# Input projection: regrouped seven-product block multiply, with spilled first products, staged left-hand sums, deeper weight prefetch and moved hooks

A Trainium2 kernel in Tile, reviewed for correctness before it was run.

## The reference

~~~python
import math
import jax, jax.numpy as jnp
from jax import lax
import numpy as np
D_MODEL = 1024
BATCH = 1
SEQ = 1024
DEPTH = 1
PLE_DIM = 256
GRID_W = 64
H_DIFF = 4
DH_DIFF = 64
DV_DIFF = 2 * DH_DIFF
H_NA = 8
DH_NA = 64
WIN_R = 8
WIN_C = 16
N_BUCKETS = 32
MAX_DIST = 128
Q_BLOCK = 128
W_A = H_DIFF * DV_DIFF
W_B = H_NA * DH_NA
D_MIX = W_A + W_B
SPLITS = (
    2 * H_DIFF * DH_DIFF,
    2 * H_DIFF * DH_DIFF,
    W_A,
    W_A,
    W_B,
    W_B,
    W_B,
    W_B,
)
D_IN = sum(SPLITS)
EPS = 1e-6
NEG = -1e30
kernel_name = "hybrid_diffattn_natten_encoder_layer"
def rms_norm(x, g):
    xf = x.astype(jnp.float32)
    y = xf * lax.rsqrt(jnp.mean(xf * xf, axis=-1, keepdims=True) + EPS)
    return (y * g.astype(jnp.float32)).astype(x.dtype)
def t5_bucket(rel):
    half = N_BUCKETS // 2
    max_exact = half // 2
    ret = jnp.where(rel > 0, half, 0)
    n = jnp.abs(rel)
    nf = jnp.maximum(n, 1).astype(jnp.float32)
    large = max_exact + (jnp.log(nf / max_exact) / math.log(MAX_DIST / max_exact)
                         * (half - max_exact)).astype(jnp.int32)
    large = jnp.minimum(large, half - 1)
    return ret + jnp.where(n < max_exact, n, large)
def diff_attention(q1, q2, k1, k2, v, lam, t5_bias):
    B, H, S, dh = q1.shape
    nb = S // Q_BLOCK
    scale = dh ** -0.5
    q1b = q1.reshape(B, H, nb, Q_BLOCK, dh).transpose(2, 0, 1, 3, 4)
    q2b = q2.reshape(B, H, nb, Q_BLOCK, dh).transpose(2, 0, 1, 3, 4)
    kpos = jnp.arange(S)
    def block(args):
        qa, qc, start = args
        qpos = start + jnp.arange(Q_BLOCK)
        bias = t5_bias[t5_bucket(kpos[None, :] - qpos[:, None])]
        bias = bias.transpose(2, 0, 1).astype(jnp.float32)[None]
        s1 = jnp.einsum('bhqd,bhkd->bhqk', qa, k1).astype(jnp.float32) * scale + bias
        s2 = jnp.einsum('bhqd,bhkd->bhqk', qc, k2).astype(jnp.float32) * scale + bias
        a = jax.nn.softmax(s1, axis=-1) - lam * jax.nn.softmax(s2, axis=-1)
        return jnp.einsum('bhqk,bhkd->bhqd', a.astype(v.dtype), v)
    out = lax.map(block, (q1b, q2b, jnp.arange(nb) * Q_BLOCK))
    return out.transpose(1, 2, 0, 3, 4).reshape(B, H, S, v.shape[-1])
def neighbourhood_attention(q, k, v, rpb):
    B, S, H, d = q.shape
    R = S // GRID_W
    kr = min(WIN_R, R)
    to_grid = lambda t: t.reshape(B, R, GRID_W, H, d).transpose(0, 3, 1, 2, 4)
    qg, kgrid, vgrid = to_grid(q), to_grid(k), to_grid(v)
    rows = jnp.arange(R)
    rs = jnp.clip(rows - kr // 2, 0, R - kr)
    rows_idx = rs[:, None] + jnp.arange(kr)
    kg = kgrid[:, :, rows_idx]
    vg = vgrid[:, :, rows_idx]
    cols = jnp.arange(GRID_W)
    cs = jnp.clip(cols - WIN_C // 2, 0, GRID_W - WIN_C)
    valid = (cols[None, :] >= cs[:, None]) & (cols[None, :] < cs[:, None] + WIN_C)
    dr = rows_idx - rows[:, None] + (WIN_R - 1)
    dc = jnp.clip(cols[None, :] - cols[:, None], -(WIN_C - 1), WIN_C - 1) + (WIN_C - 1)
    bias = rpb[:, dr][..., dc]
    bias = bias.transpose(0, 1, 3, 2, 4).astype(jnp.float32)
    s = jnp.einsum('bhrcd,bhrikd->bhrcik', qg, kg).astype(jnp.float32) * (d ** -0.5) + bias[None]
    s = jnp.where(valid[:, None, :], s, NEG)
    pr = jax.nn.softmax(s.reshape(B, H, R, GRID_W, kr * GRID_W), axis=-1)
    pr = pr.reshape(B, H, R, GRID_W, kr, GRID_W)
    o = jnp.einsum('bhrcik,bhrikd->bhrcd', pr.astype(v.dtype), vg)
    return o.transpose(0, 2, 3, 1, 4).reshape(B, S, H * d)
def setup_inputs(seed: int = 0) -> dict:
    key = jax.random.key(seed)
    ks = jax.random.split(key, 20)
    nrm = lambda k, shape, s: jax.random.normal(k, shape, jnp.float32) * s
    return {
        "x": nrm(ks[0], (BATCH, SEQ, D_MODEL), 1.0),
        "p": nrm(ks[1], (DEPTH, BATCH, SEQ, PLE_DIM), 1.0),
        "norm_g": 1.0 + nrm(ks[2], (DEPTH, D_MODEL), 0.02),
        "w_in": nrm(ks[3], (DEPTH, D_MODEL, D_IN), D_MODEL ** -0.5),
        "w_out": nrm(ks[4], (DEPTH, D_MIX, D_MODEL), D_MIX ** -0.5),
        "q_norm_a": 1.0 + nrm(ks[5], (DEPTH, DH_DIFF), 0.02),
        "k_norm_a": 1.0 + nrm(ks[6], (DEPTH, DH_DIFF), 0.02),
        "lam_q1": nrm(ks[7], (DEPTH, DH_DIFF), 0.1),
        "lam_k1": nrm(ks[8], (DEPTH, DH_DIFF), 0.1),
        "lam_q2": nrm(ks[9], (DEPTH, DH_DIFF), 0.1),
        "lam_k2": nrm(ks[10], (DEPTH, DH_DIFF), 0.1),
        "subln_g": 1.0 + nrm(ks[11], (DEPTH, DV_DIFF), 0.02),
        "t5_bias": nrm(ks[12], (N_BUCKETS, H_DIFF), 0.5),
        "q_norm_b": 1.0 + nrm(ks[13], (DEPTH, DH_NA), 0.02),
        "k_norm_b": 1.0 + nrm(ks[14], (DEPTH, DH_NA), 0.02),
        "na_rpb": nrm(ks[15], (DEPTH, H_NA, 2 * WIN_R - 1, 2 * WIN_C - 1), 0.5),
        "w_ple_gate": nrm(ks[16], (DEPTH, D_MODEL, D_MODEL), D_MODEL ** -0.5),
        "w_ple_proj": nrm(ks[17], (DEPTH, PLE_DIM, D_MODEL), 0.5 * PLE_DIM ** -0.5),
    }
def reference(x, p, norm_g, w_in, w_out, q_norm_a, k_norm_a, lam_q1, lam_k1,
              lam_q2, lam_k2, subln_g, t5_bias, q_norm_b, k_norm_b, na_rpb,
              w_ple_gate, w_ple_proj):
    B, S, _ = x.shape
    cuts = list(np.cumsum(SPLITS)[:-1])
    for i in range(DEPTH):
        xn = rms_norm(x, norm_g[i])
        proj = jnp.einsum('bsd,de->bse', xn, w_in[i])
        qa, ka, va, za, qb, kb, vb, zb = jnp.split(proj, cuts, axis=-1)
        qa = rms_norm(qa.reshape(B, S, H_DIFF, 2, DH_DIFF), q_norm_a[i])
        ka = rms_norm(ka.reshape(B, S, H_DIFF, 2, DH_DIFF), k_norm_a[i])
        q1 = qa[..., 0, :].transpose(0, 2, 1, 3)
        q2 = qa[..., 1, :].transpose(0, 2, 1, 3)
        k1 = ka[..., 0, :].transpose(0, 2, 1, 3)
        k2 = ka[..., 1, :].transpose(0, 2, 1, 3)
        va_h = va.reshape(B, S, H_DIFF, DV_DIFF).transpose(0, 2, 1, 3)
        lam_init = 0.8 - 0.6 * math.exp(-0.3 * i)
        lam = (jnp.exp(jnp.sum(lam_q1[i].astype(jnp.float32) * lam_k1[i].astype(jnp.float32)))
               - jnp.exp(jnp.sum(lam_q2[i].astype(jnp.float32) * lam_k2[i].astype(jnp.float32)))
               + lam_init)
        oa = diff_attention(q1, q2, k1, k2, va_h, lam, t5_bias)
        oa = rms_norm(oa, subln_g[i]) * (1.0 - lam_init)
        ya = oa.transpose(0, 2, 1, 3).reshape(B, S, W_A) * jax.nn.silu(za)
        qb = rms_norm(qb.reshape(B, S, H_NA, DH_NA), q_norm_b[i])
        kb = rms_norm(kb.reshape(B, S, H_NA, DH_NA), k_norm_b[i])
        vb = vb.reshape(B, S, H_NA, DH_NA)
        yb = neighbourhood_attention(qb, kb, vb, na_rpb[i]) * jax.nn.silu(zb)
        y = jnp.einsum('bse,ed->bsd', jnp.concatenate([ya, yb], axis=-1), w_out[i])
        x = x + y
        gate = jax.nn.sigmoid(jnp.einsum('bsd,de->bse', x, w_ple_gate[i]))
        x = x + gate * jnp.einsum('bsp,pd->bsd', p[i], w_ple_proj[i])
    return x
_first_inputs = setup_inputs
def setup_inputs(seed=0):
    import zlib
    import numpy as np
    out = dict(_first_inputs(seed))
    spreads = {}
    factors = {'norm_g': 4.095,
     'q_norm_a': 8.0,
     'k_norm_a': 8.0,
     'lam_q1': 3.225,
     'lam_k1': 5.011,
     'lam_q2': 8.0,
     'lam_k2': 8.0,
     'subln_g': 8.0,
     'q_norm_b': 8.0,
     'k_norm_b': 8.0}
    for name, (base, spread) in spreads.items():
        noise = np.random.default_rng([zlib.crc32(name.encode()), seed]).standard_normal(out[name].shape)
        drawn = base * np.exp(spread * noise) if base else spread * noise
        out[name] = __import__('jax').numpy.asarray(drawn.astype(out[name].dtype))
    for name, factor in factors.items():
        out[name] = (out[name] * factor).astype(out[name].dtype)
    return out
_narrow_inputs = setup_inputs
def setup_inputs(seed=0):
    out = dict(_narrow_inputs(seed))
    wider = {'lam_q1': 12.0,
     'lam_k1': 12.0,
     'lam_q2': 3.03,
     'lam_k2': 4.59,
     'subln_g': 3.49,
     'w_ple_gate': 4.11}
    for name, times in wider.items():
        mean = out[name].mean()
        out[name] = (mean + times * (out[name] - mean)).astype(out[name].dtype)
    return out
_drawn_inputs = setup_inputs
def setup_inputs(seed=0):
    import zlib
    import numpy as np
    out = dict(_drawn_inputs(seed))
    spreads = {}
    factors = {}
    for name, (base, spread) in spreads.items():
        noise = np.random.default_rng([zlib.crc32(name.encode()), seed]).standard_normal(out[name].shape)
        drawn = base * np.exp(spread * noise) if base else spread * noise
        out[name] = __import__('jax').numpy.asarray(drawn.astype(out[name].dtype))
    for name, factor in factors.items():
        out[name] = (out[name] * factor).astype(out[name].dtype)
    return out
~~~

## The kernel before

This version passed the check below.

Parts that the change does not touch are left out, as marked.

~~~python
from contextlib import ExitStack
import concourse.bass as bass
import concourse.tile as tile
from concourse import mybir
from concourse._compat import with_exitstack
F32 = mybir.dt.float32
F32R = mybir.dt.float32r
I32 = mybir.dt.int32
AF = mybir.ActivationFunctionType
OP = mybir.AluOpType
DRAM = bass.MemoryType.DRAM
PSUM = bass.MemoryType.PSUM
P = 128
D = 1024
S = 1024
D_IN = 4096
EPS = 1e-6
LAM_INIT = 0.8 - 0.6 * 1.0
BIG = 3.0e38
NB2 = 11
COL = dict(qa=0, ka=512, va=1024, za=1536, qb=2048, kb=2560, vb=3072, zb=3584)
COL0 = (0, 8, 24, 40)
WID = (24, 32, 32, 24)
OSC = 2.0 ** -40
FMAX_SC = 2.0 ** 48 * (1.0 - 2.0 ** -24)
# ... lines 26 to 30 left out
def layer_kernel(ctx, tc, x, p, ngr, w_in, w_out, gains, lamv, t5p, rpbp, w_gate, w_ple,
                 onehot, pen, sel, out):
    nc = tc.nc
    sb = ctx.enter_context(tc.tile_pool(name="sb", bufs=1))
    psp = ctx.enter_context(tc.tile_pool(name="psp", bufs=1, space=PSUM))
    dr = ctx.enter_context(tc.tile_pool(name="dr", bufs=1, space=DRAM))
# ... lines 37 to 41 left out
    def T8(shape, dt=F32, n="t8"):
        return sb.tile(shape, dt, name=nm(n), tag="b8", bufs=16)
    def T4(shape, dt=F32, n="t4"):
        return sb.tile(shape, dt, name=nm(n), tag="b4", bufs=8)
    def TA(shape, dt=F32, n="ta"):
        return sb.tile(shape, dt, name=nm(n), tag="a4", bufs=6)
    def T2(shape, dt=F32, n="t2"):
        return sb.tile(shape, dt, name=nm(n), tag="b2", bufs=NB2)
    def T15(shape, dt=F32, n="t15"):
        return sb.tile(shape, dt, name=nm(n), tag="b2", bufs=NB2)
    def TS(shape, dt=F32, n="ts"):
        return sb.tile(shape, dt, name=nm(n), tag="sm", bufs=16)
    def T16(shape, dt=F32, n="t16"):
        return sb.tile(shape, dt, name=nm(n), tag="s16", bufs=5)
    def TN(shape, dt=F32, n="tn"):
        return sb.tile(shape, dt, name=nm(n), tag="nz", bufs=10)
    def CT(shape, dt=F32, n="c"):
        n = nm(n)
        return sb.tile(shape, dt, name=n, tag=n, bufs=1)
    def PS(shape, n="ps"):
        return psp.tile(shape, F32, name=nm(n), tag="ps", bufs=4)
    def PS2(shape, n="ps2"):
        return psp.tile(shape, F32, name=nm(n), tag="ps2", bufs=2)
    def DT(shape, dt=F32, n="d"):
        n = nm(n)
        return dr.tile(shape, dt, name=n, tag=n, bufs=1)
    def raw(a):
        return a.bitcast(F32) if a.dtype == F32R else a
    def ld(o, i):
        return nc.sync.dma_start(raw(o), raw(i))
    def st(o, i):
        return nc.sync.dma_start(raw(o), raw(i))
    def stp(o, i):
        return nc.gpsimd.dma_start(raw(o), raw(i))
    cast = nc.gpsimd.dma_start
    mm = nc.tensor.matmul
    act = nc.scalar.activation
    V = nc.vector
    G = nc.gpsimd
    pt_ = T8([P, 8, 256], n="p")
    wpr = T8([P, 2, D], n="wpr")
    wpv = w_ple.rearrange("(k q) d -> q k d", q=P)
    xts = {}
    def load_p(i):
        ld(pt_[:, 2 * i:2 * i + 2], p[i * 256:i * 256 + 256, :].rearrange("(t q) d -> q t d", q=P))
    def load_x(i):
        xt = T8([P, 2, D], n="x")
        for u in range(2):
            t = 2 * i + u
            ld(xt[:, u], x[t * P:(t + 1) * P, :])
            xts[t] = xt[:, u]
    load_p(0)
    for c in range(2):
        for k in range(2):
            ld(wpr[:, k, c * 512:c * 512 + 512], wpv[:, k, c * 512:c * 512 + 512])
    load_x(0)
    ngb = T8([P, D], n="ngb")
    ld(ngb, ap_of(ngr, 0, [[0, P], [1, D]]))
    gv = CT([P, 5], n="gv")
    ld(gv, gains)
    jp = T15([P, P], I32, "jp")
    G.iota(jp, pattern=[[1, P]], base=0, channel_multiplier=-1)
    idn = CT([P, P], n="idn")
    V.tensor_scalar(idn, jp, 0.0, None, op0=OP.is_equal)
    nhalf = CT([P, 16], n="nhalf")
    V.memset(nhalf, -0.5)
    ones = CT([P, 1], n="ones")
    V.memset(ones, 1.0)
    PAIRS = (("kb", "vb"), ("qb", "ka"), ("va", "qa"))
    ORDER = (("P1", "P2", "P6", "P7", "P4", "P5", "P3"),) * 2 + (("P1", "P2", "P6", "P5", "P3", "P7", "P4"),)
    LEFT = dict(P1="A11", P2="A12", P6="S2", P5="S1", P3="S4", P7="S3", P4="A22")
    RIGHT = {
        "P1": ((1, 0, 0),),
        "P2": ((1, 1, 0),),
        "P6": ((1, 1, 1), (-1, 0, 1), (1, 0, 0)),
        "P5": ((1, 0, 1), (-1, 0, 0)),
        "P3": ((1, 1, 1),),
        "P7": ((1, 1, 1), (-1, 0, 1)),
        "P4": ((1, 1, 0), (-1, 1, 1), (1, 0, 1), (-1, 0, 0)),
    }
    chunks = [(pi, pr_, k) for pi in range(3) for pr_ in ORDER[pi] for k in range(4)]
    steps = [(pi, pr_, h) for pi in range(3) for pr_ in ORDER[pi] for h in range(2)]
    raws = {}
    wts = {}
    t3 = {}
    SHARED = (0, 1)
    def w_load(j):
        if j >= len(chunks):
            return
        pi, pr_, k = chunks[j]
        terms = RIGHT[pr_]
        if pi in SHARED:
            terms = {"P7": (), "P4": ((1, 1, 0), (-1, 0, 0))}.get(pr_, terms)
        ts = []
        for sg, rh, ch in terms:
            r = T2([P, 512], n="wraw")
            c, r0 = COL[PAIRS[pi][ch]], rh * 512 + k * P
            ld(r, w_in[r0:r0 + P, c:c + 512])
            ts.append((sg, r))
        raws[j] = ts
    def w_sum(j):
        if j >= len(chunks):
            return
        pi, pr_, k = chunks[j]
        ts = raws[j]
        if pi in SHARED and pr_ == "P7":
            raws[j] = t3[pi, k]
            return
        if pi in SHARED and pr_ == "P4":
            ts.insert(1, (-1, t3.pop((pi, k))))
        if pi in SHARED and pr_ == "P6":
            (_, r), (_, o), (_, q) = ts
            G.tensor_tensor(r, r, o, op=OP.subtract)
            t3[pi, k] = r
            G.tensor_tensor(q, q, r, op=OP.add)
            raws[j] = q
            return
        r = ts[0][1]
        for sg, o in ts[1:]:
            G.tensor_tensor(r, r, o, op=OP.add if sg > 0 else OP.subtract)
        raws[j] = r
    def w_split(j):
        if j >= len(chunks):
            return
        r = raws.pop(j)
        w = T4([P, 2, 512], F32R, n="w")
        wts[chunks[j]] = w
        act(w[:, 0], r, AF.Copy)
        V.tensor_tensor(w[:, 1], r, w.bitcast(F32)[:, 0], op=OP.subtract)
    psb = {}
    def step_mm(i, k0, k1):
        pi, pr_, h = steps[i]
        new = pr_ in ("P1", "P6", ORDER[pi][3], ORDER[pi][5])
        if new and k0 == 0:
            psb[h] = PS2([P, 2, 512], "ips")
        cont = not new
        lh, ll = XA[LEFT[pr_]]
        for k in range(k0, k1):
            w = wts[pi, pr_, k]
            for u in range(2):
                a = (2 * h + u) * P
                ps = psb[h][:, u]
                mm(ps, lh[:, k, a:a + P], w[:, 0], start=(new and k == 0), stop=False, skip_group_check=cont)
                mm(ps, lh[:, k, a:a + P], w[:, 1], start=False, stop=False, skip_group_check=cont)
                mm(ps, ll[:, k, a:a + P], w[:, 0], start=False, stop=(k == 3), skip_group_check=cont)
    U = {}
    def step_evac(i):
        pi, pr_, h = steps[i]
        ps = psb[h]
        hs = slice(2 * h, 2 * h + 2)
        if pr_ == "P1":
            if h == 0:
                U[0] = T8([P, 4, 512], n="U2")
            act(U[0][:, hs], ps, AF.Copy)
            return None
        if pr_ == "P6":
            V.tensor_tensor(U[0][:, hs], ps, U[0][:, hs], op=OP.add)
            return None
        if pr_ == ORDER[pi][3]:
            if h == 0:
                U[1] = T8([P, 4, 512], n="U3")
            V.tensor_tensor(U[1][:, hs], ps, U[0][:, hs], op=OP.add)
            return None
        c = TA([P, 2, 512], n="C")
        if pr_ == "P2":
            act(c, ps, AF.Copy)
        else:
            V.tensor_tensor(c, ps, U[pr_ == ORDER[pi][5]][:, hs], op=OP.add)
        ch = {"P2": 0, "P4": 0}.get(pr_, 1)
        half = 0 if pr_ in ("P2", "P3") else 1
        if pr_ == ORDER[pi][5]:
            ch, half = 1, 1
        return PAIRS[pi][ch], 4 * half + 2 * h, c
    wph = T8([P, 2, D], F32R, n="wph")
    wpl = T8([P, 2, D], F32R, n="wpl")
    def split_ple(c):
        cs = slice(c * 512, c * 512 + 512)
        for k in range(2):
            act(wph[:, k, cs], wpr[:, k, cs], AF.Copy)
            (G if c else V).tensor_tensor(wpl[:, k, cs], wpr[:, k, cs], wph.bitcast(F32)[:, k, cs], op=OP.subtract)
    def warm(n):
        ps = PS([P, P], "warm")
        for i in range(n):
            mm(ps, idn, idn, start=True, stop=True)
    ppd = [DT([P, D], n="ppd") for _ in range(8)]
    phl = {}
    po = {}
    pst = []
    def ple_t(t):
        tp = PS([P, 2, P], "tp")
        for k in range(2):
            nc.tensor.transpose(tp[:, k], pt_[:, t, k * P:(k + 1) * P], idn)
        h = T15([P, 2, P], F32R, "ph")
        l = T15([P, 2, P], F32R, "pl")
        act(h, tp, AF.Copy)
        V.tensor_tensor(l, tp, h.bitcast(F32), op=OP.subtract)
        phl[t] = (h, l)
    def ple_mm(t, c0=0, c1=2):
# ... lines 240 to 243 left out
        for c in range(c0, c1):
            cs = slice(c * 512, c * 512 + 512)
            ps = PS([P, 512], "pps")
            for i, (a, w) in enumerate(((h, wph), (l, wph), (h, wpl))):
                for k in range(2):
                    mm(ps, a[:, k], w[:, k, cs], start=(i + k == 0), stop=(i + k == 3))
            if c == 0:
                act(o[:, cs], ps, AF.Copy, scale=0.5)
            else:
                V.tensor_scalar(o[:, cs], ps, 0.5, None, op0=OP.mult)
        if c1 == 2:
            pst.append(lambda: st(ppd[t], o))
    def ple_st():
        while pst:
            pst.pop(0)()
    XA = {}
    a21d = DT([P, 2, 4, 512], F32R, n="a21")
    def x_tiles(*names):
        for n in names:
            XA[n] = (T8([P, 4, 512], F32R, n="xh"), T8([P, 4, 512], F32R, n="xl"))
    def xq(kc, hf):
        return XA["A%d%d" % (hf + 1, kc // 4 + 1)]
    def xh(kc, a, b):
        return xq(kc, a // 512)[0][:, kc % 4, a % 512:a % 512 + b - a]
# ... lines 268 to 270 left out
    def x_norm(t):
        xt = xts.pop(t)
        ss = TS([P, 1], n="xss")
        hat = TA([P, D], n="xhat")
        act(hat, xt, AF.Square, accum_out=ss)
        ms = TS([P, 1], n="xms")
        V.tensor_scalar(ms, ss, 1.0 / D, EPS, op0=OP.mult, op1=OP.add)
        rs = TS([P, 1], n="xrs")
        G.tensor_tensor(rs, ms, nhalf[:, 0:1], op=OP.pow)
        V.scalar_tensor_tensor(hat, xt, rs, ngb, op0=OP.mult, op1=OP.mult)
        xhats[t] = hat
    def split(n, ts, src, low):
        h, l = XA[n]
        act(h[:, :, ts], src, AF.Copy)
        low.tensor_tensor(l[:, :, ts], src, h.bitcast(F32)[:, :, ts], op=OP.subtract)
    def x_trans(t):
        hat = xhats.pop(t)
        u = t % 4
        ts = slice(u * P, u * P + P)
        pt = [PS([P, 4, P], "xtp") for _ in range(2)]
        for b in range(2):
            for k in range(4):
                kc = 4 * b + k
                nc.tensor.transpose(pt[b][:, k], hat[:, kc * P:(kc + 1) * P], idn)
        if t < 4:
            split("A11", ts, pt[0], V)
            split("A12", ts, pt[1], V)
            return
        if "tmp" not in XA:
            XA["tmp"] = T8([P, 4, 4, P], n="stmp")
        a21, s1, s2, s4 = [XA["tmp"][:, j] for j in range(4)]
        act(a21, pt[0], AF.Copy)
        sp = TA([P, 2, 4, P], F32R, n="a21s")
        act(sp[:, 0], pt[0], AF.Copy)
        V.tensor_tensor(s1, pt[1], a21, op=OP.add)
        split("A22", ts, pt[1], V)
        f = lambda n, i: XA[n][i].bitcast(F32)[:, :, ts]
        G.tensor_tensor(s2, s1, f("A11", 0), op=OP.subtract)
        G.tensor_tensor(s2, s2, f("A11", 1), op=OP.subtract)
        split("S2", ts, s2, V)
        split("S1", ts, s1, V)
        G.tensor_tensor(s4, f("A12", 0), s2, op=OP.subtract)
        G.tensor_tensor(s4, s4, f("A12", 1), op=OP.add)
        split("S4", ts, s4, V)
        V.tensor_tensor(sp[:, 1], a21, sp.bitcast(F32)[:, 0], op=OP.subtract)
        pst.append(lambda: st(a21d[:, :, :, ts], sp))
        G.tensor_tensor(a21, f("A11", 0), a21, op=OP.subtract)
        G.tensor_tensor(a21, a21, f("A11", 1), op=OP.add)
        split("S3", ts, a21, V)
    def x_reload():
        XA["A21"] = (T8([P, 4, 512], F32R, n="xh"), T8([P, 4, 512], F32R, n="xl"))
        for i in range(2):
            ld(XA["A21"][i], a21d[:, i])
    qkd = {n: (DT([4, P, S], F32R, n=n + "h"), DT([4, P, S], F32R, n=n + "l")) for n in ("qa", "ka", "qb", "kb")}
    vad = (DT([S, 512], F32R, n="vah"), DT([S, 512], F32R, n="val"))
    vbd = DT([S, 512], n="vb")
    gk = CT([P, 2], n="gk")
    g64 = lambda v: v.rearrange("p u (g d) -> p (u g) d", d=64)
    def qk_norm1(ps):
        ss = T16([P, 16], n="qss")
        for u in range(2):
            sq = T2([P, 512], n="sq")
            act(sq, ps[:, u], AF.Square)
            V.tensor_reduce(ss[:, 8 * u:8 * u + 8], sq.rearrange("p (g d) -> p g d", d=64), op=OP.add,
                            axis=mybir.AxisListType.X)
        ms = T16([P, 16], n="qms")
        V.tensor_scalar(ms, ss, 1.0 / 64, EPS, op0=OP.mult, op1=OP.add)
        rs = T16([P, 16], n="qrs")
        G.tensor_tensor(rs, ms, nhalf, op=OP.pow)
        return ps, rs
    def qk_norm2(ps, rs):
        V.tensor_tensor(g64(ps), g64(ps), rs[:, :, None].to_broadcast([P, 16, 64]), op=OP.mult)
    def qk_trans(n, t0, qn, us=(0, 1)):
        if us[0] == 0:
            qst[0] = TA([P, 4, 256], F32R, "sth"), TA([P, 4, 256], F32R, "stl")
        sh, sl = qst[0]
        for u in us:
# ... lines 348 to 350 left out
            if n == "qb":
                i0 = lambda r: tp.rearrange("p g (r j c) -> p g r j c", r=2, j=4)[:, :, r]
                sel_ = lambda s, r: s.rearrange("p g (j r c) -> p g j r c", j=4, r=4)[:, :, :, 2 * u + r]
                for r in range(2):
                    act(sel_(sh, r), i0(r), AF.Copy)
                for r in range(2):
                    V.tensor_tensor(sel_(sl, r), i0(r), sel_(sh.bitcast(F32), r), op=OP.subtract)
            else:
                cs = slice(u * P, u * P + P)
                if n[0] == "k":
                    sc = gk[:, 0:1] if n == "ka" else gk[:, 1:2]
                    act(sh[:, :, cs], tp, AF.Copy, scale=sc)
                    V.scalar_tensor_tensor(sl[:, :, cs], tp, sc, sh.bitcast(F32)[:, :, cs],
                                           op0=OP.mult, op1=OP.subtract)
                else:
                    act(sh[:, :, cs], tp, AF.Copy)
                    low = lambda cs=cs, tp=tp: V.tensor_tensor(sl[:, :, cs], tp, sh.bitcast(F32)[:, :, cs],
                                                               op=OP.subtract)
                    if len(us) == 1:
                        zl.append(low)
                    else:
                        low()
        if us[-1] == 1:
            pst.append(lambda: qk_store(n, t0, sh, sl))
    qst = {}
    def qk_store(n, t0, sh, sl):
        for s, d in zip((sh, sl), qkd[n]):
            if n == "qb":
                q4, r0 = t0 // 4, 4 * ((t0 // 2) % 2)
                for g in range(4):
                    st(ap_of(d, g * P * S + q4 * 512 + r0 * 16, [[S, P], [128, 4], [1, 64]]),
                       s[:, g].rearrange("p (j m) -> p j m", j=4))
            else:
                st(d[:, :, t0 * P:(t0 + 2) * P].rearrange("g p s -> p g s"), s)
    def v_evac(n, t0, c):
        if n == "vb":
            pst.append(lambda: st(vbd[t0 * P:(t0 + 2) * P, :].rearrange("(u q) d -> q u d", q=P), c))
        else:
            h = TA([P, 2, 512], F32R, "vah")
            act(h, c, AF.Copy)
            V.tensor_tensor(c, c, h.bitcast(F32), op=OP.subtract)
            for d, v in zip(vad, (h, c)):
                pst.append(lambda d=d, v=v: st(d[t0 * P:(t0 + 2) * P, :].rearrange("(u q) d -> q u d", q=P), v))
    def lam_loads():
        lv = T15([P, 4, 64], n="lv")
        ld(lv, ap_of(lamv, 0, [[0, P], [64, 4], [1, 64]]))
        t5t = T2([32, P], n="t5t")
        V.memset(t5t, 0.0)
        ld(t5t[:, 0:4], t5p)
        selt = T2([32, 256], n="sel")
        ld(selt, sel)
        return lv, t5t, selt
    nlam = CT([P, 1], n="nlam")
    btd = DT([4, 2048], n="btd")
    def lam_and_t5():
        lv, t5t, selt = lam_in
        pr = T15([P, 2, 64], n="lpr")
        V.tensor_tensor(pr, lv[:, 0:4:2], lv[:, 1:4:2], op=OP.mult)
        dt_ = TS([P, 2], n="ldot")
        V.tensor_reduce(dt_, pr, op=OP.add, axis=mybir.AxisListType.X)
        V.tensor_scalar(dt_, dt_, 88.0, None, op0=OP.min)
        ex = TS([P, 2], n="lex")
        act(ex, dt_, AF.Exp)
        lm = TS([P, 1], n="lam")
        V.tensor_tensor(lm, ex[:, 0:1], ex[:, 1:2], op=OP.subtract)
        V.tensor_scalar(lm, lm, LAM_INIT, -1.0, op0=OP.add, op1=OP.mult)
        V.tensor_scalar(nlam, lm, 1e25, -1e25, op0=OP.min, op1=OP.max)
        bt = [T4([4, D], n="bt") for _ in range(2)]
        ps = PS([P, 512], "t5ps")
        mm(ps[:, 0:256], t5t, selt, start=True, stop=True)
        act(bt[0][:, 896:1024], ps[0:4, 0:128], AF.Copy)
        act(bt[1][:, 0:128], ps[0:4, 128:256], AF.Copy)
        V.tensor_copy(bt[0][:, 0:896], ps[0:4, 0:1].to_broadcast([4, 896]))
        V.tensor_copy(bt[1][:, 128:1024], ps[0:4, 255:256].to_broadcast([4, 896]))
        for g in range(2):
            st(btd[:, g * D:(g + 1) * D], bt[g])
    zraw = {}
    zw = {}
    def z_load(col):
        r = T4([P, 8, P], n="zraw")
        ld(r, w_in[:, col:col + P].rearrange("(k q) d -> q k d", q=P))
        zraw[col] = r
    def z_split(col, k0=0, k1=8):
        r = zraw[col]
        if k0 == 0:
            zw[col] = T8([P, 2, 8, P], F32R, n="zw")
        w = zw[col]
        act(w[:, 0, k0:k1], r[:, k0:k1], AF.Copy)
        def low():
            V.tensor_tensor(w[:, 1, k0:k1], r[:, k0:k1], w.bitcast(F32)[:, 0, k0:k1], op=OP.subtract)
        zl.append(low)
    zl = []
    zp = []
    def z_low():
        while zl:
            zl.pop(0)()
    def z_fin():
        while zp:
            zp.pop(0)()
    def z_mm(col, us):
        z_low()
        w = zw[col]
        for hf in range(2):
            a, b = hf * 512, hf * 512 + 512
            ps = PS([P, 512], "zps")
            for kc in range(8):
# ... lines 457 to 459 left out
                if kc < 7:
                    yield 3
            th = T2([P, 512], n="zth")
            act(th, ps, AF.Tanh, scale=0.5)
            def fin(th=th, ps=ps, hf=hf):
                V.scalar_tensor_tensor(th, th, 1.0, ps, op0=OP.add, op1=OP.mult)
                us[hf] = th
                if col < COL["qb"]:
                    st(uad[(col - COL["za"]) // P][:, hf * 512:hf * 512 + 512], th)
            zp.append(fin)
            yield 3
    uad = DT([4, P, S], n="uad")
    ybd = (DT([4, P, S], F32R, n="ybh"), DT([4, P, S], F32R, n="ybl"))
    kb = {}
    qb = {}
    Rt = {}
    Vw = {}
    def load_k(pr):
        k1 = T8([P, 2, S], F32R, n="K1")
        h, l = qkd["kb"]
        for (dst, s) in ((k1[0:64], h), (k1[64:128], l), (K2[pr % 2][0:64], h)):
            ld(dst, s[pr].rearrange("(h d) s -> d h s", h=2))
        kb[pr] = k1
    def load_q(pr, R):
        q1 = T4([P, 2, 512], F32R, n="Q1")
        h, l = qkd["qb"]
        for (dst, s) in ((q1[0:64], h), (q1[64:128], h), (Q2[R][0:64], l)):
            ld(dst, s[pr, :, R * 512:(R + 1) * 512].rearrange("(h d) s -> d h s", h=2))
        qb[pr, R] = q1
    def load_r(pr):
        r = []
        for h in range(2):
            t = TA([P, 752], n="R")
            ld(t, ap_of(rpbp, (2 * pr + h) * 23 * 48 + 1, [[48, 8], [1, 16], [1, 752]]))
            r.append(t)
        Rt[pr] = r
    def load_v(pr, R, j):
        w = WID[j]
        v = T15([P, 3, P], n="Vw")
        for m in range(3):
            r0 = 4 * R + 4 * m
            ld(v[0:4 * w, m], ap_of(vbd, (r0 * 64 + COL0[j]) * 512 + pr * P, [[64 * 512, 4], [512, w], [1, P]]))
        Vw[pr, R, j] = v
    na = {}
    def na_s(pr, R, j):
        w = WID[j]
        n = 12 * w
        r0 = 4 if R else 0
        pss = PS2([P, 2, 512], "nsp")
        for h in range(2):
# ... lines 510 to 514 left out
    def na_e(pr, R, j):
        w = WID[j]
        n = 12 * w
        U0 = 0 if R else 4
        V0 = 8 if j == 0 else 0
        pss = na[pr, R, j]
        s = TA([P, 2, 384], n="nas")
# ... lines 522 to 562 left out
    def na_y(pr, R, j):
        ps = pvs.pop((pr, R, j))
        y = T15([P, 8, 16], n="nay")
        view = lambda a: a.rearrange("p (R r j c) -> p R r j c", R=2, r=8, j=4)[:, R, :, j]
        V.tensor_tensor(y, ps.rearrange("p (r c) -> p r c", c=16),
                        ub[pr][R].rearrange("p (r j c) -> p r j c", r=8, j=4)[:, :, j], op=OP.mult)
        if (R, j) == (0, 0):
            ybt[pr] = T8([P, 2, S], F32R, n="yb")
        t = ybt[pr]
        act(view(t[:, 0]), y, AF.Copy)
        G.tensor_tensor(view(t[:, 1]), y, view(t.bitcast(F32)[:, 0]), op=OP.subtract)
        if (R, j) == (1, 3):
            for i in range(2):
                stp(ybd[i][pr], t[:, i])
    K2 = []
    Q2 = []
    def na_consts_k():
        for _ in range(2):
            k = T8([P, 2, S], F32R, n="K2")
            for h in range(2):
                cast(k[64:128, h], pen)
            K2.append(k)
    def na_consts_q():
        for R in range(2):
            q = T4([P, 2, 512], F32R, n="Q2")
            for h in range(2):
                cast(q[64:128, h], onehot[:, R * 512:(R + 1) * 512])
            Q2.append(q)
    def load_r0():
        t = T8([P, 2, 752], n="R0")
        Rt[0] = [t[:, h] for h in range(2)]
        for h in range(2):
            ld(t[:, h], ap_of(rpbp, h * 23 * 48 + 1, [[48, 8], [1, 16], [1, 752]]))
    sclw = CT([P, 2], n="sclw")
    wor = {}
    def load_wout(half, kc):
        r = T4([P, D], n="wor")
        ld(r, w_out[half * 512 + kc * P:half * 512 + (kc + 1) * P, :])
        wor[half, kc] = r
    def split_wout(half, kc):
        g, k = divmod(kc, 2)
        if k == 0:
            wo[half, g] = (T8([P, 2, D], F32R, n="woh"), T8([P, 2, D], F32R, n="wol"))
        h, l = wo[half, g]
        sc = sclw[:, half:half + 1]
        r = wor.pop((half, kc))
        act(h[:, k], r, AF.Copy, scale=sc)
        zl.append(lambda: V.scalar_tensor_tensor(l[:, k], r, sc, h.bitcast(F32)[:, k], op0=OP.mult, op1=OP.subtract))
    kd = {}
    qd = {}
    vd = {}
    Td = {}
    def load_kd(h):
        k = T8([P, 2, S], F32R, n="K")
        for i in range(2):
            ld(k[64 * i:64 * i + 64], qkd["ka"][i][h].rearrange("(m d) s -> d m s", m=2))
        kd[h] = k
    def load_qd(h, hf):
        r = []
        for i in range(2):
            q = T4([P, 2, 512], F32R, n="Q")
            for g in range(2):
                ld(q[64 * g:64 * g + 64], qkd["qa"][i][h, :, hf * 512:(hf + 1) * 512].rearrange("(m d) s -> d m s", m=2))
            r.append(q)
        qd[h, hf] = r
    def load_vd(h):
        r = []
        for i in range(2):
            v = T4([P, 8, P], F32R, n="V")
            ld(v, vad[i][:, h * P:(h + 1) * P].rearrange("(k q) d -> q k d", q=P))
            r.append(v)
        vd[h] = r
    def load_t(h):
        t = T8([P, 1920], n="T")
        ld(t, ap_of(btd, h * 2048, [[1, P], [1, 1920]]))
        Td[h] = t
    wo = {}
    def early():
        load_kd(0)
        load_qd(0, 0)
        load_t(0)
    zseq = [("zb", 0), ("zb", 1), ("za", 0), ("zb", 2), ("za", 1), ("zb", 3), ("za", 2), ("za", 3)]
    def z_stream():
        for i, (n, g) in enumerate(zseq):
            col = COL[n] + g * P
            if i + 2 < len(zseq):
                z_load(COL[zseq[i + 2][0]] + zseq[i + 2][1] * P)
            u = {}
            if n == "zb":
                ub[g] = u
            k = 0
            for c in z_mm(col, u):
                k += 1
                if k in (8, 12) and i + 1 < len(zseq):
                    z_split(COL[zseq[i + 1][0]] + zseq[i + 1][1] * P, k - 8, k - 4)
                yield c
    zs = z_stream()
    done = [0]
    def fill(n):
        z_low()
        while done[0] < n:
            c = next(zs, None)
            if c is None:
                return
            done[0] += c
    units = [(pr, R, j) for pr in range(4) for R in range(2) for j in range(4)]
    def pre(i):
        if i >= len(units):
            return
        pr, R, j = units[i]
        if j == 0:
            if R == 0:
                load_q(pr, 1)
            elif pr + 1 < 4:
                load_q(pr + 1, 0)
        if (R, j) == (0, 2) and pr + 1 < 4:
            load_k(pr + 1)
        if (R, j) == (1, 2) and pr + 1 < 4:
            load_r(pr + 1)
        if i + 2 < len(units):
            load_v(*units[i + 2])
    w_load(0)
    w_load(1)
    load_p(1)
    w_load(2)
    w_load(3)
    load_x(1)
    load_p(2)
    load_p(3)
    load_x(2)
    warm(4)
    ple_t(0)
    warm(4)
    split_ple(0)
    ple_t(1)
    split_ple(1)
    x_tiles("A11", "A12", "A22")
    for j in range(4):
        w_sum(j)
    x_norm(0)
    ple_mm(0)
    ple_t(2)
    w_split(0)
    x_norm(1)
    ple_mm(1)
    ple_t(3)
    w_split(1)
    x_trans(0)
    ple_mm(2)
    ple_st()
    w_split(2)
    x_trans(1)
    x_norm(2)
    ple_mm(3)
    ple_st()
    w_split(3)
    for j in range(4, 6):
        w_load(j)
        w_sum(j)
    load_x(3)
    x_norm(3)
    for i in range(2):
        V.tensor_scalar(gk[:, i:i + 1], gv[:, 2 * i:2 * i + 1], gv[:, 2 * i + 1:2 * i + 2], 0.125,
                        op0=OP.mult, op1=OP.mult)
    def s0():
        ple_t(4)
        x_trans(2)
        ple_mm(4)
        x_norm(4)
        x_trans(3)
    def s1():
        ple_t(5)
        ple_mm(5)
        x_norm(5)
        ple_t(6)
        ple_t(7)
    def s2():
        x_norm(6)
        ple_mm(6)
        x_norm(7)
        ple_mm(7)
        x_tiles("S1", "S2", "S3", "S4")
        x_trans(4)
    def s3():
        x_trans(5)
    def s4():
        x_trans(6)
        x_trans(7)
    def n28():
        x_reload()
    NA0 = 28
    hooks = {
        0: s0, 1: s1, 2: s2, 3: s3, 4: s4,
        18: lambda: lam_in.extend(lam_loads()),
        20: lambda: lam_and_t5(),
        NA0 + 6: x_reload,
        NA0 + 8: lambda: na_consts_k(),
        NA0 + 9: lambda: load_k(0),
        NA0 + 12: lambda: (na_consts_q(), load_q(0, 0), z_load(COL["zb"]), load_r0()),
        NA0 + 13: lambda: (z_split(COL["zb"], 0, 4), z_split(COL["zb"], 4, 8), load_v(0, 0, 0), load_v(0, 0, 1), pre(0), z_load(COL["zb"] + P)),
    }
    lam_in = []
    normed = []
    for i in range(len(steps) + 2):
        w_load(6 + 2 * i)
        if i < len(steps):
            step_mm(i, 0, 2)
        ready, normed = normed, []
        got = step_evac(i - 1) if 0 < i <= len(steps) else None
        w_split(4 + 2 * i)
        for n, t0, c, rs in ready:
            qk_norm2(c, rs)
        if got:
            n, t0, c = got
            if n[0] == "v":
                v_evac(n, t0, c)
            else:
                normed.append((n, t0, c, qk_norm1(c)[1]))
        w_load(7 + 2 * i)
        if i in hooks:
            hooks[i]()
        if i < len(steps):
            step_mm(i, 2, 3)
        if i == len(steps):
            na_s(*units[0])
            na_e(*units[0])
            na_n(*units[0])
        for n, t0, c, rs in ready:
            qk_trans(n, t0, c)
        w_split(5 + 2 * i)
        w_sum(6 + 2 * i)
        w_sum(7 + 2 * i)
        if i < len(steps):
            step_mm(i, 3, 4)
        ple_st()
    z_low()
    ple_st()
    V.tensor_scalar(sclw[:, 0:1], gv[:, 4:5], 0.5 * (1.0 - LAM_INIT), None, op0=OP.mult)
    V.memset(sclw[:, 1:2], 0.5)
    yaT = []
    xpd = [DT([P, D], n="xpd") for _ in range(8)]
    def load_yb(t):
        yt = T4([P, 2, 4, P], F32R, n="ybt")
        for i in range(2):
            ld(yt[:, i], ybd[i][:, :, t * P:(t + 1) * P].rearrange("g p s -> p g s"))
        return yt
    def load_xr(t, c):
        xt = T2([P, 512], n="xr")
        ld(xt, x[t * P:(t + 1) * P, c * 512:(c + 1) * 512])
        return xt
    def outb():
# ... lines 814 to 817 left out
        for t in range(8):
# ... lines 819 to 821 left out
            for c in range(2):
                cs = slice(c * 512, c * 512 + 512)
                xt = xn
                if (t, c) != (7, 1):
                    xn = load_xr(t + c, 1 - c)
                ps = PS([P, 512], "obp")
                for k in range(4):
# ... lines 829 to 832 left out
                    if k < 3:
                        yield 3
                ev = T2([P, 512], n="oev")
                act(ev, ps, AF.Copy)
                G.tensor_tensor(ev, ev, xt, op=OP.add)
                st(xpd[t][:, cs], ev)
                yield 3
    ob = outb()
    def fillb(n):
        while n > 0:
            c = next(ob, None)
            if c is None:
                return
            n -= c
    sd = {}
    def d_s(i, m):
# ... lines 849 to 856 left out
        for c in range(2):
            cs = slice(c * 512, c * 512 + 512)
            for g in range(2):
                mm(ps[:, cs], q[g][:, m, u * P:(u + 1) * P], k[:, cs], start=(g == 0), stop=(g == 1))
        tls.append(ps)
    def d_e(i, m):
        h, qt = divmod(i, 8)
# ... lines 864 to 868 left out
        V.tensor_tensor_reduce(out=s, in0=ps, in1=back(Td[h][:, :], 1919 - (896 - P * qt), [[-1, S]]), scale=-1.0,
                               scalar=BIG, op0=OP.add, op1=OP.min, accum_out=mx)
        act(s, s, AF.Exp, bias=mx, scale=-1.0, accum_out=z[:, m:m + 1])
    rzs = {}
    def d_a(i):
        (s1, s2), z = [v[0] for v in sd[i][0]], sd[i][1]
        if i % 2 == 0:
            rzs[i // 2] = TS([P, 2, 2], n="drz")
# ... lines 877 to 879 left out
        V.tensor_scalar(c, rz[:, 1:2], z[:, 0:1], nlam, op0=OP.mult, op1=OP.mult)
        act(s2, s2, AF.Copy, scale=c)
        G.tensor_tensor(s1, s1, s2, op=OP.add)
    aT = {}
    tps = {}
    def d_t(i, g):
        if i % 2 == 0 and g == 0:
            aT[i // 2] = (T8([P, 8, 256], F32R, n="aTh"), T8([P, 8, 256], F32R, n="aTl"))
        ah, al = aT[i // 2]
        s1 = sd[i][0][0][0]
        if g:
            sd.pop(i)
        cs = slice((i % 2) * P, (i % 2) * P + P)
        tp = PS([P, 4, P], "dtp")
        for k in range(4):
            kc = 4 * g + k
            nc.tensor.transpose(tp[:, k], s1[:, kc * P:(kc + 1) * P], idn)
        act(ah[:, 4 * g:4 * g + 4, cs], tp, AF.Copy)
        tps[i, g] = tp
    def d_l(i, g):
        ah, al = aT[i // 2]
        cs = slice((i % 2) * P, (i % 2) * P + P)
        V.tensor_tensor(al[:, 4 * g:4 * g + 4, cs], tps.pop((i, g)), ah.bitcast(F32)[:, 4 * g:4 * g + 4, cs],
                        op=OP.subtract)
    pvst = {}
    uts = {}
    def load_u(pi):
        h, q2 = divmod(pi, 4)
        uts[pi] = T15([P, 256], n="ut")
        ld(uts[pi], uad[h, :, q2 * 256:(q2 + 1) * 256])
    def d_pv(pi, k0):
        h, q2 = divmod(pi, 4)
# ... lines 912 to 1034 left out
    NI = 32
# ... lines 1036 to 1047 left out
    NU = len(units)
    RATE = 10.0
# ... lines 1050 to 1081 left out
    NP = NI // 2
# ... lines 1083 to 1097 left out
    WSPLIT = {(4, 0): [(1, 2)], (4, 1): [(1, 3)], (31, 0): [(0, 0)], (31, 1): [(0, 1)], (32, 0): [(0, 2)], (32, 1): [(0, 3)]}
# ... lines 1099 to 1183 left out
def kernel(**inputs):
# ... lines 1185 to 1204 left out
    for n, v in arr.items():
# ... lines 1206 to 1208 left out
        args.append(nc.dram_tensor(f"in_{n}_dram", v.shape, dt, kind="ExternalInput").ap())
    args.append(nc.dram_tensor("out_0_dram", (S, D), F32, kind="ExternalOutput").ap())
# ... lines 1211 to 1215 left out
~~~

## The change

All `P1`/`P2` products, which need only the first half of the tokens, now run first for the three column pairs. The five remaining products follow per pair, so the sums `S1` to `S4` can be built over several steps. The right-hand sums chain through `tk`, so a chunk loads one raw weight tile, or two for `P5`, and prefetch grows to `LA = 8`. `P1` of pairs 1 and 2 is parked in DRAM and reloaded, and `ngb` moves to the 4 KiB tag to make room in the 8 KiB tag.

~~~diff
--- before.py
+++ after.py
@@ -94,9 +94,9 @@
     for c in range(2):
         for k in range(2):
             ld(wpr[:, k, c * 512:c * 512 + 512], wpv[:, k, c * 512:c * 512 + 512])
     load_x(0)
-    ngb = T8([P, D], n="ngb")
+    ngb = T4([P, D], n="ngb")
     ld(ngb, ap_of(ngr, 0, [[0, P], [1, D]]))
     gv = CT([P, 5], n="gv")
     ld(gv, gains)
     jp = T15([P, P], I32, "jp")
@@ -107,59 +107,43 @@
     V.memset(nhalf, -0.5)
     ones = CT([P, 1], n="ones")
     V.memset(ones, 1.0)
     PAIRS = (("kb", "vb"), ("qb", "ka"), ("va", "qa"))
-    ORDER = (("P1", "P2", "P6", "P7", "P4", "P5", "P3"),) * 2 + (("P1", "P2", "P6", "P5", "P3", "P7", "P4"),)
+    SEQ = [(pi, n) for pi in range(3) for n in ("P1", "P2")]
+    SEQ += [(pi, n) for pi in range(3) for n in ("P5", "P6", "P7", "P4", "P3")]
     LEFT = dict(P1="A11", P2="A12", P6="S2", P5="S1", P3="S4", P7="S3", P4="A22")
-    RIGHT = {
-        "P1": ((1, 0, 0),),
-        "P2": ((1, 1, 0),),
-        "P6": ((1, 1, 1), (-1, 0, 1), (1, 0, 0)),
-        "P5": ((1, 0, 1), (-1, 0, 0)),
-        "P3": ((1, 1, 1),),
-        "P7": ((1, 1, 1), (-1, 0, 1)),
-        "P4": ((1, 1, 0), (-1, 1, 1), (1, 0, 1), (-1, 0, 0)),
-    }
-    chunks = [(pi, pr_, k) for pi in range(3) for pr_ in ORDER[pi] for k in range(4)]
-    steps = [(pi, pr_, h) for pi in range(3) for pr_ in ORDER[pi] for h in range(2)]
+    RIGHT = dict(P1=((0, 0),), P2=((1, 0),), P5=((0, 1), (0, 0)), P6=((1, 1),), P7=((0, 0),), P4=((1, 0),),
+                 P3=((1, 1),))
+    chunks = [(pi, n, k) for pi, n in SEQ for k in range(4)]
+    steps = [(pi, n, h) for pi, n in SEQ for h in range(2)]
     raws = {}
     wts = {}
-    t3 = {}
-    SHARED = (0, 1)
+    tk = {}
     def w_load(j):
         if j >= len(chunks):
             return
-        pi, pr_, k = chunks[j]
-        terms = RIGHT[pr_]
-        if pi in SHARED:
-            terms = {"P7": (), "P4": ((1, 1, 0), (-1, 0, 0))}.get(pr_, terms)
-        ts = []
-        for sg, rh, ch in terms:
+        pi, n, k = chunks[j]
+        raws[j] = []
+        for rh, ch in RIGHT[n]:
             r = T2([P, 512], n="wraw")
             c, r0 = COL[PAIRS[pi][ch]], rh * 512 + k * P
             ld(r, w_in[r0:r0 + P, c:c + 512])
-            ts.append((sg, r))
-        raws[j] = ts
+            raws[j].append(r)
     def w_sum(j):
         if j >= len(chunks):
             return
-        pi, pr_, k = chunks[j]
-        ts = raws[j]
-        if pi in SHARED and pr_ == "P7":
-            raws[j] = t3[pi, k]
-            return
-        if pi in SHARED and pr_ == "P4":
-            ts.insert(1, (-1, t3.pop((pi, k))))
-        if pi in SHARED and pr_ == "P6":
-            (_, r), (_, o), (_, q) = ts
-            G.tensor_tensor(r, r, o, op=OP.subtract)
-            t3[pi, k] = r
-            G.tensor_tensor(q, q, r, op=OP.add)
-            raws[j] = q
-            return
-        r = ts[0][1]
-        for sg, o in ts[1:]:
-            G.tensor_tensor(r, r, o, op=OP.add if sg > 0 else OP.subtract)
+        pi, n, k = chunks[j]
+        r = raws[j][0]
+        if n == "P5":
+            G.tensor_tensor(r, r, raws[j][1], op=OP.subtract)
+            tk[1, k] = r
+        elif n == "P6":
+            G.tensor_tensor(r, r, tk.pop((1, k)), op=OP.subtract)
+            tk[2, k] = r
+        elif n == "P7":
+            G.tensor_tensor(r, tk[2, k], r, op=OP.subtract)
+        elif n == "P4":
+            G.tensor_tensor(r, r, tk.pop((2, k)), op=OP.subtract)
         raws[j] = r
     def w_split(j):
         if j >= len(chunks):
             return
@@ -170,9 +154,9 @@
         V.tensor_tensor(w[:, 1], r, w.bitcast(F32)[:, 0], op=OP.subtract)
     psb = {}
     def step_mm(i, k0, k1):
         pi, pr_, h = steps[i]
-        new = pr_ in ("P1", "P6", ORDER[pi][3], ORDER[pi][5])
+        new = pr_ not in ("P2", "P4")
         if new and k0 == 0:
             psb[h] = PS2([P, 2, 512], "ips")
         cont = not new
         lh, ll = XA[LEFT[pr_]]
@@ -184,35 +168,40 @@
                 mm(ps, lh[:, k, a:a + P], w[:, 0], start=(new and k == 0), stop=False, skip_group_check=cont)
                 mm(ps, lh[:, k, a:a + P], w[:, 1], start=False, stop=False, skip_group_check=cont)
                 mm(ps, ll[:, k, a:a + P], w[:, 0], start=False, stop=(k == 3), skip_group_check=cont)
     U = {}
+    ud = [None] + [DT([P, 4, 512], n="ud") for _ in range(2)]
+    def u_reload(pi):
+        U[0] = T8([P, 4, 512], n="U0")
+        ld(U[0], ud[pi])
     def step_evac(i):
-        pi, pr_, h = steps[i]
+        pi, n, h = steps[i]
         ps = psb[h]
         hs = slice(2 * h, 2 * h + 2)
-        if pr_ == "P1":
+        if n == "P1" and pi == 0:
             if h == 0:
-                U[0] = T8([P, 4, 512], n="U2")
+                U[0] = T8([P, 4, 512], n="U0")
             act(U[0][:, hs], ps, AF.Copy)
             return None
-        if pr_ == "P6":
+        if n == "P5":
+            if h == 0:
+                U[1] = T8([P, 4, 512], n="U1")
+            act(U[1][:, hs], ps, AF.Copy)
+            return None
+        if n == "P6":
             V.tensor_tensor(U[0][:, hs], ps, U[0][:, hs], op=OP.add)
-            return None
-        if pr_ == ORDER[pi][3]:
-            if h == 0:
-                U[1] = T8([P, 4, 512], n="U3")
-            V.tensor_tensor(U[1][:, hs], ps, U[0][:, hs], op=OP.add)
+            G.tensor_tensor(U[1][:, hs], U[1][:, hs], U[0][:, hs], op=OP.add)
             return None
         c = TA([P, 2, 512], n="C")
-        if pr_ == "P2":
+        if n == "P1":
+            act(c, ps, AF.Copy)
+            pst.append(lambda: st(ud[pi][:, hs], c))
+            return None
+        if n == "P2":
             act(c, ps, AF.Copy)
         else:
-            V.tensor_tensor(c, ps, U[pr_ == ORDER[pi][5]][:, hs], op=OP.add)
-        ch = {"P2": 0, "P4": 0}.get(pr_, 1)
-        half = 0 if pr_ in ("P2", "P3") else 1
-        if pr_ == ORDER[pi][5]:
-            ch, half = 1, 1
-        return PAIRS[pi][ch], 4 * half + 2 * h, c
+            V.tensor_tensor(c, ps, U[n != "P4"][:, hs], op=OP.add)
+        return PAIRS[pi][n in ("P7", "P3")], (0 if n in ("P2", "P3") else 4) + 2 * h, c
     wph = T8([P, 2, D], F32R, n="wph")
     wpl = T8([P, 2, D], F32R, n="wpl")
     def split_ple(c):
         cs = slice(c * 512, c * 512 + 512)
@@ -295,29 +284,39 @@
         if t < 4:
             split("A11", ts, pt[0], V)
             split("A12", ts, pt[1], V)
             return
-        if "tmp" not in XA:
-            XA["tmp"] = T8([P, 4, 4, P], n="stmp")
-        a21, s1, s2, s4 = [XA["tmp"][:, j] for j in range(4)]
+        a21 = T2([P, 4, P], n="xa21")
+        s1 = T2([P, 4, P], n="xs")
         act(a21, pt[0], AF.Copy)
         sp = TA([P, 2, 4, P], F32R, n="a21s")
         act(sp[:, 0], pt[0], AF.Copy)
         V.tensor_tensor(s1, pt[1], a21, op=OP.add)
         split("A22", ts, pt[1], V)
-        f = lambda n, i: XA[n][i].bitcast(F32)[:, :, ts]
-        G.tensor_tensor(s2, s1, f("A11", 0), op=OP.subtract)
-        G.tensor_tensor(s2, s2, f("A11", 1), op=OP.subtract)
-        split("S2", ts, s2, V)
         split("S1", ts, s1, V)
-        G.tensor_tensor(s4, f("A12", 0), s2, op=OP.subtract)
-        G.tensor_tensor(s4, s4, f("A12", 1), op=OP.add)
-        split("S4", ts, s4, V)
         V.tensor_tensor(sp[:, 1], a21, sp.bitcast(F32)[:, 0], op=OP.subtract)
         pst.append(lambda: st(a21d[:, :, :, ts], sp))
+        xs[t] = (a21, s1)
+    xs = {}
+    def x_sums1(t):
+        ts = slice((t % 4) * P, (t % 4) * P + P)
+        a21, s = xs[t]
+        f = lambda n, i: XA[n][i].bitcast(F32)[:, :, ts]
+        G.tensor_tensor(s, s, f("A11", 0), op=OP.subtract)
+        G.tensor_tensor(s, s, f("A11", 1), op=OP.subtract)
         G.tensor_tensor(a21, f("A11", 0), a21, op=OP.subtract)
         G.tensor_tensor(a21, a21, f("A11", 1), op=OP.add)
+    def x_sums2(t):
+        ts = slice((t % 4) * P, (t % 4) * P + P)
+        a21, s = xs[t]
+        f = lambda n, i: XA[n][i].bitcast(F32)[:, :, ts]
+        split("S2", ts, s, V)
         split("S3", ts, a21, V)
+        G.tensor_tensor(s, f("A12", 0), s, op=OP.subtract)
+        G.tensor_tensor(s, s, f("A12", 1), op=OP.add)
+    def x_sums3(t):
+        ts = slice((t % 4) * P, (t % 4) * P + P)
+        split("S4", ts, xs.pop(t)[1], V)
     def x_reload():
         XA["A21"] = (T8([P, 4, 512], F32R, n="xh"), T8([P, 4, 512], F32R, n="xl"))
         for i in range(2):
             ld(XA["A21"][i], a21d[:, i])
@@ -390,13 +389,16 @@
             act(h, c, AF.Copy)
             V.tensor_tensor(c, c, h.bitcast(F32), op=OP.subtract)
             for d, v in zip(vad, (h, c)):
                 pst.append(lambda d=d, v=v: st(d[t0 * P:(t0 + 2) * P, :].rearrange("(u q) d -> q u d", q=P), v))
+    t5z = []
+    def t5_zero():
+        t5z.append(T2([32, P], n="t5t"))
+        V.memset(t5z[0], 0.0)
     def lam_loads():
+        t5t = t5z[0]
         lv = T15([P, 4, 64], n="lv")
         ld(lv, ap_of(lamv, 0, [[0, P], [64, 4], [1, 64]]))
-        t5t = T2([32, P], n="t5t")
-        V.memset(t5t, 0.0)
         ld(t5t[:, 0:4], t5p)
         selt = T2([32, 256], n="sel")
         ld(selt, sel)
         return lv, t5t, selt
@@ -680,8 +682,9 @@
         if (R, j) == (1, 2) and pr + 1 < 4:
             load_r(pr + 1)
         if i + 2 < len(units):
             load_v(*units[i + 2])
+    LA = 8
     w_load(0)
     w_load(1)
     load_p(1)
     w_load(2)
@@ -715,12 +718,13 @@
     x_norm(2)
     ple_mm(3)
     ple_st()
     w_split(3)
-    for j in range(4, 6):
+    load_x(3)
+    for j in range(4, LA):
         w_load(j)
-        w_sum(j)
-    load_x(3)
+    w_sum(4)
+    w_sum(5)
     x_norm(3)
     for i in range(2):
         V.tensor_scalar(gk[:, i:i + 1], gv[:, 2 * i:2 * i + 1], gv[:, 2 * i + 1:2 * i + 2], 0.125,
                         op0=OP.mult, op1=OP.mult)
@@ -740,32 +744,49 @@
         x_norm(6)
         ple_mm(6)
         x_norm(7)
         ple_mm(7)
-        x_tiles("S1", "S2", "S3", "S4")
+        x_tiles("S1")
         x_trans(4)
     def s3():
         x_trans(5)
+        x_tiles("S2", "S3")
+        x_sums1(4)
     def s4():
         x_trans(6)
+        x_sums2(4)
+        x_sums1(5)
+    def s5():
+        x_tiles("S4")
         x_trans(7)
-    def n28():
-        x_reload()
-    NA0 = 28
+        x_sums3(4)
+        x_sums2(5)
+        x_sums1(6)
+    def s6():
+        x_sums3(5)
+        x_sums2(6)
+        x_sums1(7)
+    def s7():
+        x_sums3(6)
+        x_sums2(7)
+    NS = len(steps)
     hooks = {
-        0: s0, 1: s1, 2: s2, 3: s3, 4: s4,
-        18: lambda: lam_in.extend(lam_loads()),
-        20: lambda: lam_and_t5(),
-        NA0 + 6: x_reload,
-        NA0 + 8: lambda: na_consts_k(),
-        NA0 + 9: lambda: load_k(0),
-        NA0 + 12: lambda: (na_consts_q(), load_q(0, 0), z_load(COL["zb"]), load_r0()),
-        NA0 + 13: lambda: (z_split(COL["zb"], 0, 4), z_split(COL["zb"], 4, 8), load_v(0, 0, 0), load_v(0, 0, 1), pre(0), z_load(COL["zb"] + P)),
+        0: s0, 1: s1, 2: s2, 3: s3, 4: s4, 5: s5, 6: s6, 7: s7, 8: lambda: x_sums3(7),
+        20: lambda: (u_reload(1), t5_zero()),
+        22: lambda: lam_in.extend(lam_loads()),
+        24: lambda: lam_and_t5(),
+        30: lambda: u_reload(2),
+        NS - 7: x_reload,
+        NS - 5: lambda: na_consts_k(),
+        NS - 3: lambda: (load_k(0), load_r0()),
+        NS - 2: lambda: (na_consts_q(), load_q(0, 0), z_load(COL["zb"])),
+        NS - 1: lambda: (load_v(0, 0, 0), load_v(0, 0, 1), z_split(COL["zb"], 0, 4), z_split(COL["zb"], 4, 8),
+                         pre(0), z_load(COL["zb"] + P)),
     }
     lam_in = []
     normed = []
     for i in range(len(steps) + 2):
-        w_load(6 + 2 * i)
+        w_load(LA + 2 * i)
         if i < len(steps):
             step_mm(i, 0, 2)
         ready, normed = normed, []
         got = step_evac(i - 1) if 0 < i <= len(steps) else None
@@ -777,9 +798,9 @@
             if n[0] == "v":
                 v_evac(n, t0, c)
             else:
                 normed.append((n, t0, c, qk_norm1(c)[1]))
-        w_load(7 + 2 * i)
+        w_load(LA + 1 + 2 * i)
         if i in hooks:
             hooks[i]()
         if i < len(steps):
             step_mm(i, 2, 3)
~~~

## The check

The check is the build for the chip, then a run in the instruction-level simulator with its race detector on. The run must end, and the outputs must be finite and agree with the reference within bounds. The ways it can end:

A. it passes
B. a data race: two accesses to the same memory (SBUF, PSUM or DRAM) that nothing orders, a PSUM bank conflict among them
C. a semaphore race: a wait that different increments can meet, or an increment or clear that is not ordered with a wait and can change what the wait sees
D. deadlock or hang: instructions wait on each other for ever, whether the build finds the cycle, the simulator stops, or the run times out
E. NaN or inf turns up in an output or on the way
F. wrong values: finite, but they differ from the reference by more than the check allows
G. a read of memory that was never written or still holds another tile's data, or an access out of bounds
H. the build refuses the kernel: no space, an operand or instruction that the hardware rules do not allow, or a check of the builder such as low-precision accumulation
I. the chip stops the program with an error

## The review, before the run

**Algebra.** `w_sum` gives T1 = B12−B11 (`P5`), T2 = B22−T1 (`P6`), T3 = T2−B11 = B22−B12 (`P7`) and B21−T2 (`P4`). Evacuation gives:
- `P2`: P1+P2 = C11.
- `P6`: `U[0]` = P1+P6 and `U[1]` = P5+P1+P6.
- `P7`: P7+`U[1]` = C22.
- `P4`: P7+P4+`U[0]` = C21.
- `P3`: P3+`U[1]` = C12.

The returned pair member and token half agree with these. T2 is never overwritten while held, since `P7` and `P4` write into their own raw tile. The extra roundings are fp32-sized.

**PSUM.** Only `P2` and `P4` continue a group (`new = pr_ not in ("P2", "P4")`). Each follows its partner by two steps, after that partner's evacuation. Every new `PS2` tile comes after evacuation of the old one, so two slots suffice.

**U and the DRAM spill.** `ud[1]` is stored in steps 5 and 6, `ud[2]` in steps 9 and 10; the lambda captures per-call locals. `u_reload(1)` runs in step 20, after `step_evac(19)`, the last reader of the old `U[0]`. `u_reload(2)` in step 30 likewise follows evacuation of step 29. `P6` of pairs 1 and 2 is evacuated from steps 25 and 35. Tile tracks these DRAM tiles, as it already does `a21d`.

**Left sums.** `sp[:, 1]` and the `S1` split read `a21` and `s1` before `x_sums1` changes them. `S2` and `S3` are split before `s` becomes `S4`. `S1` is complete in step 5 (used at 12), `S2`/`S3` in step 7 (used from 14), `S4` in step 8 (used at 20).

**Tag b8, 16 slots.** From step 13: A11, A12, A22 and S1–S4 take 14, plus `U[0]` and `U[1]`, exactly 16. Later tiles replace dead ones:
- A21 (35) takes S1, last used at 33.
- K2 (37) takes S2, last used at 35.
- K1 and R0 (39) take S3, last used at 37.
- `zw` (41) takes `U[0]`, last used at 40.

**Tag b4, 8 slots.** `ngb` plus six `w` tiles is 7, with room for one `ple_mm` output if it lives here. Step 24 reaches 8 if the `bt` tiles are still held. Steps 40 and 41 reach 8.

**Tag b2, 11 slots: the least trusted place.** Two points exceed 11 in program order.
- Step 5: raws 15–19 and five x temporaries are 10, and `x_trans(7)` adds two, making 12. The blocked write is `s1` of token tile 7. `w_split(15)`, `x_sums3(4)` and `x_sums2(5)` each free a slot, and none needs that write.
- Step 24: raws 48–55, `t5t`, `lv` and `selt` fill 11, then raws 56, 57 and `lpr` are wanted. T2 tiles 48–51 cannot go until raws 56–59 arrive, which looks like a cycle. However, `w_split(52)` needs only `w_sum(52)` and a free b4 slot, so raw 56 gets in. The `t5t`/`selt` matmul does not use `lpr`, so its tiles go free for raw 57 and `lpr`. The `bt` tiles, which precede `w53` in b4, depend only on that matmul.

The old version also overcommitted b2: in its step 2, chunk 11's load reached 13 while `ple_mm(6)` and `ple_mm(7)` still held four tiles. Ready work was scheduled around that. For the pair-0 and pair-2 remaining products the peak is 9.

**Tag a4, 6 slots.** Steps 2 and 4 reach 6. At step 42, `qa` tiles 0 and 2 meet `nas`, `sth` and `stl`. The transposes free the first `qa` tile without needing `sth`, so there is no cycle.

**Tail.** `qa` is now last: it is normalised at 41 and 42 and transposed at 42 and 43. The loop runs to 43 and `ple_st` issues the stores. `kb`, `qb` and `vb` are stored before their reloads.

**Other checks.** `w_load`, `w_sum` and `w_split` stay in order with `LA = 8`. GpSimd's new add uses SBUF only. `t5t` is fully zeroed before its partial load. No shown code still uses `ORDER`, `SHARED`, `t3` or `tmp`.

Chances: A 87%, B 1%, C 1%, D 5%, E 1%, F 2%, G 1%, H 2%, I 0%.

Forecast: A.

## The result

The version deadlocked.

~~~text
DeadlockException: Deadlock detected!
Tile xs_223_847 (needed by I-851, InstTensorTensor from kernel.py::293) is waiting for a slot of tag 'b2' of pool 'sb' (bufs=11); all of that tag's slots are held by wraw_182_665, wraw_193_712, wraw_202_744, wraw_213_811, wraw_217_832, xa21_185_677, xa21_205_756, xa21_222_846, xs_171_607, xs_186_678, xs_206_757.
If the tiles on a line above must be live at the same time, raise bufs= for their tag or give some of them another tag.
  line 1232, in kernel: with tile.TileContext(nc) as tc:
~~~

## The repair

A later version passed the same check. Against the failing version:

~~~diff
--- before.py
+++ after.py
@@ -746,26 +746,26 @@
         x_norm(7)
         ple_mm(7)
         x_tiles("S1")
         x_trans(4)
     def s3():
         x_trans(5)
         x_tiles("S2", "S3")
         x_sums1(4)
     def s4():
+        x_sums2(4)
         x_trans(6)
-        x_sums2(4)
         x_sums1(5)
     def s5():
         x_tiles("S4")
-        x_trans(7)
         x_sums3(4)
         x_sums2(5)
+        x_trans(7)
         x_sums1(6)
     def s6():
         x_sums3(5)
         x_sums2(6)
         x_sums1(7)
     def s7():
         x_sums3(6)
         x_sums2(7)
     NS = len(steps)
~~~

## Which parts matter

Each of these was run through the same check:

- only the part of the repair at lines 755 to 756 (from `x_trans(6)`) of the failing version: deadlocked, as before
- only the part of the repair at lines 760 to 763 (from `x_trans(7)`) of the failing version: passed the check

## Why

The change moves the left-hand temporaries out of the single 8 KiB tile `XA["tmp"]`. Each of token tiles 4 to 7 now takes two tiles from tag `b2`: `a21 = T2([P, 4, P], n="xa21")` and `s1 = T2([P, 4, P], n="xs")`. They stay live across steps: `a21` until the `S3` split in `x_sums2`, `s1` until the `S4` split in `x_sums3`. The tag has `NB2 = 11` slots and also holds the prefetched raw weights, which `LA = 8` keeps in flight.

Counting the name numbers through the loop places every holder:
- `wraw_182`, `193`, `202`, `213` and `217` are chunks 15 to 19.
- `xs_171`, `xs_186` and `xs_206` belong to token tiles 4, 5 and 6.
- `xa21_185`, `205` and `222` belong to token tiles 5, 6 and 7.
- The waiter `xs_223` is `s1` of token tile 7, in step 5. Twelve tiles want eleven slots.

The waiter is first written by `V.tensor_tensor(s1, pt[1], a21, op=OP.add)` inside `x_trans(7)`. In `s5`, `x_trans(7)` stands before `x_sums3(4)`, which is the last use of `xs_171`, and before `x_sums2(5)`, the last use of `xa21_185`. `w_split(15)`, the last use of chunk 15, comes after the hook in the same step. The last uses of the other eight holders come later still.

Each of these last uses is an ACT copy followed by a Vector subtract. On Vector they stand behind the blocked add. On ACT they stand behind the copy of `split("S1", ts, s1, V)`, which reads the unwritten `s1`. So, in code order, the waiter comes first and everything that would free a slot is queued behind it on both engines. The waiter needs a slot from those instructions, and the message shows every holder still in its slot.

The second part of the repair puts `x_sums3(4)` and `x_sums2(5)` before `x_trans(7)`. That frees `xs_171` and `xa21_185` first. At the add, the tag then holds five raws, `xs` of tiles 5, 6 and 7, and `xa21` of tiles 6 and 7: ten of eleven. This part alone passed. It removes the overcommitment at that point, so it cures the fault and does not merely quiet the check.

The first part, which moves `x_sums2(4)` ahead of `x_trans(6)`, deadlocked alone. At step 4 the original order peaks at five raws (13 to 17) and six x temporaries, exactly eleven, and `xs_206` did get its slot. At step 5 `xa21` of tile 4 is already gone in either order, so this part cannot lower the count there. It only adds margin at step 4.

The evidence does not settle why the scheduler failed to bring the later ACT and Vector work forward. No data dependency of `x_sums3(4)`, `x_sums2(5)` or `w_split(15)` on `s1` is visible. An in-order reading per engine fits the message and both partial runs, but the scheduler's rule itself is not shown. A twelfth slot would also match the count (not run; whether SBUF has room is not shown).

## On a chip

This fault never reaches a chip: the exception is raised at `with tile.TileContext(nc) as tc:` while the kernel is being built, so there is no program to run. If the same order were emitted with these waits, it would hang, because the Trainium skill's page "TensorE: Matmul & The Clock Gate" gives ScalarE and VectorE strict first-in-first-out queues; that case was not run.

## The review in hindsight

The review called tag `b2` the least trusted place, counted twelve tiles at step 5, and named the tile that the tool reports: "The blocked write is `s1` of token tile 7." It then closed the point with "each free a slot, and none needs that write", and gave D only 5%.

The missing check was the engine and the code position of each release. `x_sums3(4)`, `x_sums2(5)` and `w_split(15)` all follow `x_trans(7)`, and each is an ACT copy with a Vector subtract. The blocked add is on Vector, and the next user of `s1` is the ACT copy in `split("S1", ts, s1, V)`. Having no data dependency does not put them ahead of either.

The precedent, "Ready work was scheduled around that", did not carry over. There the waiting write was a load issued by `nc.sync`, and four of the holders were last read by TensorE matmuls in `ple_mm`. Likewise, the step 24 argument rests in part on a matmul freeing `t5t` and `selt`, and the repaired version passes with that code unchanged.

The algebra, PSUM and other tags it judged safe were not contradicted; the passing repair leaves them alone.

## What to carry to other kernels

When temporaries move into a slot-limited tag and live across loop steps, count the tag in code order at every first write. Where the count exceeds `bufs`, list the last user of each holder with its engine and position. Do not count on a later instruction of the blocked engine, or of an engine that waits for the blocked result, to free the slot: here no such instruction freed one. Place the consumers that free slots before the producer that needs them, as the part of the repair that passed alone does.
